# Start-up and forget-gate work of the first layer rearranged: constant loads on another queue, gate weights split in pieces, norm statistics one step earlier, finer waits on the tensor engine

A Trainium2 kernel in raw Bass, reviewed for correctness before it was run.

## The reference

~~~python
import math
import jax, jax.numpy as jnp
from jax import lax
import numpy as np
D_MODEL = 2048
BATCH = 1
SEQ = 256
DEPTH = 2
CHUNK = 64
RMS_EPS = 1e-6
NEG = -1e30
HEAD_DIM_AB = 128
N_HEADS_A = 8
N_HEADS_B = 8
A_LEFT_CHUNKS = 8
A_BAND = A_LEFT_CHUNKS + 1
A_REL_CLIP = 128
B_BLOCK = 128
A_W = N_HEADS_A * HEAD_DIM_AB
B_W = N_HEADS_B * HEAD_DIM_AB
AB_IN = 3 * A_W + 3 * B_W + N_HEADS_B
AB_OUT = A_W + B_W
HEAD_DIM_C = 64
N_Q_HEADS_C = 32
N_KV_HEADS_C = 4
WINDOW_C = 128
C_BAND = WINDOW_C // CHUNK
C_QW = N_Q_HEADS_C * HEAD_DIM_C
C_KVW = N_KV_HEADS_C * HEAD_DIM_C
C_IN = C_QW + 2 * C_KVW
T5_NUM_BUCKETS = 32
T5_MAX_DISTANCE = 128
D_FF = 4 * D_MODEL
kernel_name = "hybrid_chunked_fox_swa_sink_trunk"
def rmsnorm(x, g):
    xf = x.astype(jnp.float32)
    y = xf * lax.rsqrt(jnp.mean(xf * xf, axis=-1, keepdims=True) + RMS_EPS)
    return (y * g.astype(jnp.float32)).astype(x.dtype)
def chunk_band(t, n_band):
    b, s, h, d = t.shape
    nc = s // CHUNK
    tc = t.reshape(b, nc, CHUNK, h, d)
    pad = jnp.zeros((b, n_band - 1, CHUNK, h, d), t.dtype)
    tp = jnp.concatenate([pad, tc], axis=1)
    idx = jnp.arange(nc)[:, None] + jnp.arange(n_band)[None, :]
    band = tp[:, idx].reshape(b, nc, n_band * CHUNK, h, d)
    valid = jnp.repeat(idx >= n_band - 1, CHUNK, axis=1)
    return band, valid
def chunked_relbias_attention(q, k, v, rel_table):
    b, s, h, d = q.shape
    nc = s // CHUNK
    qc = q.reshape(b, nc, CHUNK, h, d)
    kb, valid = chunk_band(k, A_BAND)
    vb, _ = chunk_band(v, A_BAND)
    i = jnp.arange(CHUNK)[:, None]
    j = jnp.arange(A_BAND * CHUNK)[None, :]
    dist = i + (A_BAND - 1) * CHUNK - j
    rel_idx = jnp.clip(dist, -A_REL_CLIP, A_REL_CLIP) + A_REL_CLIP
    bias = jnp.transpose(rel_table[rel_idx], (2, 0, 1)).astype(jnp.float32)
    sc = jnp.einsum('bcqhd,bckhd->bchqk', qc, kb).astype(jnp.float32) * (d ** -0.5) + bias
    sc = jnp.where(valid[None, :, None, None, :], sc, NEG)
    p = jax.nn.softmax(sc, axis=-1).astype(v.dtype)
    o = jnp.einsum('bchqk,bckhd->bcqhd', p, vb)
    return o.reshape(b, s, h, d)
def forgetting_attention(q, k, v, f_logit):
    b, s, h, d = q.shape
    cum = jnp.cumsum(jax.nn.log_sigmoid(f_logit.astype(jnp.float32)), axis=1)
    cum = jnp.transpose(cum, (0, 2, 1))
    outs = []
    for blk in range(s // B_BLOCK):
        q0 = blk * B_BLOCK
        kend = q0 + B_BLOCK
        sc = jnp.einsum('bqhd,bkhd->bhqk', q[:, q0:kend], k[:, :kend]).astype(jnp.float32) * (d ** -0.5)
        sc = sc + cum[:, :, q0:kend, None] - cum[:, :, None, :kend]
        mask = (q0 + jnp.arange(B_BLOCK))[:, None] >= jnp.arange(kend)[None, :]
        sc = jnp.where(mask, sc, NEG)
        p = jax.nn.softmax(sc, axis=-1).astype(v.dtype)
        outs.append(jnp.einsum('bhqk,bkhd->bqhd', p, v[:, :kend]))
    return jnp.concatenate(outs, axis=1)
def t5_bucket(rel):
    nb = T5_NUM_BUCKETS // 2
    max_exact = nb // 2
    ret = jnp.where(rel > 0, nb, 0)
    n = jnp.abs(rel)
    n_f = jnp.maximum(n, 1).astype(jnp.float32)
    large = max_exact + (jnp.log(n_f / max_exact) / math.log(T5_MAX_DISTANCE / max_exact)
                         * (nb - max_exact)).astype(jnp.int32)
    large = jnp.minimum(large, nb - 1)
    return ret + jnp.where(n < max_exact, n, large)
def sliding_sink_gqa(q, k, v, sinks, t5_table):
    b, s, hq, d = q.shape
    hkv = k.shape[2]
    g = hq // hkv
    nc = s // CHUNK
    L = C_BAND * CHUNK
    qc = q.reshape(b, nc, CHUNK, hkv, g, d)
    kb, valid = chunk_band(k, C_BAND)
    vb, _ = chunk_band(v, C_BAND)
    i = jnp.arange(CHUNK)[:, None]
    j = jnp.arange(L)[None, :]
    rel = j - (C_BAND - 1) * CHUNK - i
    bias = jnp.transpose(t5_table[t5_bucket(rel)], (2, 0, 1)).reshape(hkv, g, CHUNK, L)
    sc = jnp.einsum('bcqngd,bclnd->bcngql', qc, kb).astype(jnp.float32) * (d ** -0.5)
    sc = sc + bias.astype(jnp.float32)
    sc = jnp.where(valid[None, :, None, None, None, :], sc, NEG)
    sink = sinks.astype(jnp.float32).reshape(hkv, g, 1, 1)
    m = jnp.maximum(jnp.max(sc, axis=-1, keepdims=True), sink)
    e = jnp.exp(sc - m)
    p = (e / (jnp.sum(e, axis=-1, keepdims=True) + jnp.exp(sink - m))).astype(v.dtype)
    o = jnp.einsum('bcngql,bclnd->bcqngd', p, vb)
    return o.reshape(b, s, hq, d)
def ab_mixer(h, w_in, b_f, rel_table, w_out):
    b, s, _ = h.shape
    proj = jnp.einsum('bsd,de->bse', h, w_in)
    cuts = [A_W, 2 * A_W, 3 * A_W, 3 * A_W + B_W, 3 * A_W + 2 * B_W, 3 * A_W + 3 * B_W]
    qa, ka, va, qb, kb, vb, fb = jnp.split(proj, cuts, axis=-1)
    hd = lambda t, nh: t.reshape(b, s, nh, HEAD_DIM_AB)
    oa = chunked_relbias_attention(hd(qa, N_HEADS_A), hd(ka, N_HEADS_A), hd(va, N_HEADS_A), rel_table)
    ob = forgetting_attention(hd(qb, N_HEADS_B), hd(kb, N_HEADS_B), hd(vb, N_HEADS_B), fb + b_f)
    o = jnp.concatenate([oa.reshape(b, s, A_W), ob.reshape(b, s, B_W)], axis=-1)
    return jnp.einsum('bse,ed->bsd', o, w_out)
def c_mixer(h, w_in, sinks, t5_table, w_out):
    b, s, _ = h.shape
    proj = jnp.einsum('bsd,de->bse', h, w_in)
    q, k, v = jnp.split(proj, [C_QW, C_QW + C_KVW], axis=-1)
    o = sliding_sink_gqa(q.reshape(b, s, N_Q_HEADS_C, HEAD_DIM_C),
                         k.reshape(b, s, N_KV_HEADS_C, HEAD_DIM_C),
                         v.reshape(b, s, N_KV_HEADS_C, HEAD_DIM_C), sinks, t5_table)
    return jnp.einsum('bse,ed->bsd', o.reshape(b, s, C_QW), w_out)
def sqrelu_mlp(h, w1, w2):
    u = jax.nn.relu(jnp.einsum('bsd,df->bsf', h, w1))
    return jnp.einsum('bsf,fd->bsd', u * u, w2)
def setup_inputs(seed: int = 0) -> dict:
    key = jax.random.key(seed)
    ks = jax.random.split(key, 13)
    n_even = (DEPTH + 1) // 2
    n_odd = DEPTH // 2
    nrm = jax.random.normal
    f32 = jnp.float32
    return {
        "x": nrm(ks[0], (BATCH, SEQ, D_MODEL), f32),
        "ab_w_in": nrm(ks[1], (n_even, D_MODEL, AB_IN), f32) * D_MODEL ** -0.5,
        "ab_b_f": 2.0 + 0.1 * nrm(ks[2], (n_even, N_HEADS_B), f32),
        "ab_rel_bias": 0.2 * nrm(ks[3], (n_even, 2 * A_REL_CLIP + 1, N_HEADS_A), f32),
        "ab_w_out": nrm(ks[4], (n_even, AB_OUT, D_MODEL), f32) * AB_OUT ** -0.5,
        "c_w_in": nrm(ks[5], (n_odd, D_MODEL, C_IN), f32) * D_MODEL ** -0.5,
        "c_sinks": 0.5 * nrm(ks[6], (n_odd, N_Q_HEADS_C), f32),
        "c_w_out": nrm(ks[7], (n_odd, C_QW, D_MODEL), f32) * C_QW ** -0.5,
        "t5_bias": 0.2 * nrm(ks[8], (T5_NUM_BUCKETS, N_Q_HEADS_C), f32),
        "norm_gains": 1.0 + 0.05 * nrm(ks[9], (DEPTH, 4, D_MODEL), f32),
        "mlp_w1": nrm(ks[10], (DEPTH, D_MODEL, D_FF), f32) * D_MODEL ** -0.5,
        "mlp_w2": nrm(ks[11], (DEPTH, D_FF, D_MODEL), f32) * D_FF ** -0.5,
    }
def reference(x, ab_w_in, ab_b_f, ab_rel_bias, ab_w_out, c_w_in, c_sinks, c_w_out,
              t5_bias, norm_gains, mlp_w1, mlp_w2):
    for layer in range(DEPTH):
        g = norm_gains[layer]
        li = layer // 2
        h = rmsnorm(x, g[0])
        if layer % 2 == 0:
            y = ab_mixer(h, ab_w_in[li], ab_b_f[li], ab_rel_bias[li], ab_w_out[li])
        else:
            y = c_mixer(h, c_w_in[li], c_sinks[li], t5_bias, c_w_out[li])
        x = x + rmsnorm(y, g[1])
        h = rmsnorm(x, g[2])
        x = x + rmsnorm(sqrelu_mlp(h, mlp_w1[layer], mlp_w2[layer]), g[3])
    return x
_drawn_inputs = setup_inputs
def setup_inputs(seed=0):
    import zlib
    import numpy as np
    out = dict(_drawn_inputs(seed))
    spreads = {}
    factors = {'c_sinks': 8.0}
    for name, (base, spread) in spreads.items():
        noise = np.random.default_rng([zlib.crc32(name.encode()), seed]).standard_normal(out[name].shape)
        drawn = base * np.exp(spread * noise) if base else spread * noise
        out[name] = __import__('jax').numpy.asarray(drawn.astype(out[name].dtype))
    for name, factor in factors.items():
        out[name] = (out[name] * factor).astype(out[name].dtype)
    return out
~~~

## The kernel before

This version passed the check below.

Parts that the change does not touch are left out, as marked.

~~~python
import numpy as np
import concourse.bass as bass
from concourse import mybir
from contextlib import ExitStack
D = 2048
T = 256
P = 128
NT = T // P
KT = D // P
NB = 512
X_COLS = [(0, 256), (256, 512)] + [(c, c + NB) for c in range(NB, D, NB)]
XPARTS = 10
STEPS = 8
KS = KT // STEPS
UNITS = 4
KU = KT // UNITS
KEEP_WARM = {0: 5, 1: 9, 2: 13, 3: 9}
RING = 4
LEAD = 3
CHUNKS = 4
H0, HA, HD0 = 16, 8, 128
H1, HD1 = 32, 64
HPG = 4
EPS = 1e-6
NEG = -1e30
LOWEST = -3e38
RELW = 383
TSLOTS = 4
LAYER0_IN = ["q", "k", "v"] * 4
MLP = (["w1"] * 4 + ["w2"] * 4) * CHUNKS
KINDS = LAYER0_IN + ["o"] * 4 + MLP + ["ckv"] + ["cq"] * 4 + ["o"] * 4 + MLP
B_IN0, B_OUT0, B_MLP0 = 0, 12, 16
B_IN1, B_OUT1, B_MLP1 = 48, 53, 57
ACT_READS = ("q", "k", "v", "ckv", "cq", "w1", "o")
FLIPPED = (0, 3) + tuple(range(B_IN1 + 1, B_OUT1))
DVE_READS = ("w2", "o")
# ... lines 37 to 48 left out
FILL_HT = [F_H0, F_H1, F_H2, F_H3]
# ... lines 50 to 74 left out
LAST = [(0, 0, "dve"), (1, 0, "dve"), (2, 0, "pool"), (0, 1, "dve"), (3, 0, "pool"), (1, 1, "dve"), (2, 1, "pool"), (3, 1, "dve")]
LAST_BY_DVE = [(ch, t) for ch, t, by in LAST if by == "dve"]
LAST_BY_POOL = [(ch, t) for ch, t, by in LAST if by == "pool"]
PAIR = [(0, p) for p in range(6)] + [(1, p) for p in range(6)] + [(0, 6), (0, 7), (1, 6), (1, 7)]
def trunk(nc, x, ab_w_in, ab_b_f, ab_rel, ab_w_out, c_w_in, c_sinks, c_w_out, t5, gains, w1, w2,
          consts, onehot, out):
    f32, f32r = mybir.dt.float32, mybir.dt.float32r
    ALU, ACT = mybir.AluOpType, mybir.ActivationFunctionType
    AX = mybir.AxisListType
    ctx = ExitStack()
    with ctx:
        def sb(name, shape, dt=f32):
            return ctx.enter_context(nc.sbuf_tensor(name, shape, dt))
        def sem(name):
            return ctx.enter_context(nc.semaphore(name))
# ... lines 90 to 123 left out
        NH = H0 + H1
# ... lines 125 to 140 left out
        t5row = p_sb[0:H1, 1, 0:RELW + 1]
        rel_in = pT_sb[:, 0, 0:2 * HA].rearrange("p (a h) -> p a h", a=2)
        t5_in = pT_sb[0:32, 0, 32:64]
        gain_in = pT_sb[0:64, 1, 0:P]
        rel_dram = nc.dram_tensor("rel_rows", (HA, RELW + 1), f32, kind="Internal").ap()
        t5_dram = nc.dram_tensor("t5_rows", (H1, RELW + 1), f32, kind="Internal").ap()
        def bank(name):
            return ctx.enter_context(nc.psum_tensor(name, [P, NB], f32))
        sums = [[bank(f"sums{i}{t}") for t in range(NT)] for i in range(2)]
        tr0 = bank("tr0")
        att = [bank(f"att{i}") for i in range(3)]
        tr = [tr0, att[2]]
        raw_loaded = [sem(f"raw_loaded{u}") for u in range(UNITS)]
        hi_ready, lo_ready, step_done = sem("hi_ready"), sem("lo_ready"), sem("step_done")
        tile0_done, junk_zero = sem("tile0_done"), sem("junk_zero")
        sums_read_act, sums_read_dve = sem("sums_read_act"), sem("sums_read_dve")
        stage_ready = sem("stage_ready")
        tr_filled, tr_read_act, tr_read_dve = sem("tr_filled"), sem("tr_read_act"), sem("tr_read_dve")
        half_loaded = [sem(f"half_loaded{u}") for u in range(2)]
        x_loaded, x_ready = [sem(f"x_loaded{c}") for c in range(len(X_COLS))], sem("x_ready")
        square_done, ssy_summed, root_y, rstdy_ready = sem("square_done"), sem("ssy_summed"), sem("root_y"), sem("rstdy_ready")
        root_x, rstdx_ready, xsq = sem("root_x"), sem("rstdx_ready"), sem("xsq")
        y_zero, y_scaled = sem("y_zero"), sem("y_scaled")
        gain_loaded = sem("gain_loaded")
        ident_loaded, wf_zero, gateT_ready, p_zero = sem("ident_loaded"), sem("wf_zero"), sem("gateT_ready"), sem("p_zero")
        c_loaded, gin_loaded, wf_loaded = sem("c_loaded"), sem("gin_loaded"), sem("wf_loaded")
        gainT_filled, gainT_ready = sem("gainT_filled"), sem("gainT_ready")
        start_own, start_set = sem("start_own"), sem("start_set")
        rel_filled, rel_copied, t5_filled, t5_copied = sem("rel_filled"), sem("rel_copied"), sem("t5_filled"), sem("t5_copied")
        rows_stored = sem("rows_stored")
        table_loaded = [sem(f"table_loaded{i}") for i in range(TSLOTS)]
        table_ready = sem("table_ready")
# ... lines 173 to 204 left out
        def _(sp):
            def load(src, n, slot):
                if isinstance(n, int):
                    if n >= UNITS:
                        sp.wait_ge(lo_ready, 2 * (n - UNITS + 1))
                else:
                    sp.wait_ge(lo_ready, 2 * n - 2 * (UNITS - 1))
                sp.dma_start(raw[:, slot], src.rearrange("(k p) n -> p k n", p=P)).then_inc(raw_loaded[slot], 16)
            def load_step(m):
                k0 = m % 2 * KS
# ... lines 215 to 225 left out
            def load_mlp(layer, b0):
                def chunk(c):
                    for j in range(4):
                        load_block(w1[layer], 0, c * D + j * NB, b0 + 8 * c + j)
                    for j in range(4):
                        load_block(w2[layer], c * D, j * NB, b0 + 8 * c + 4 + j)
                with sp.Fori(0, CHUNKS) as c:
                    chunk(c)
            sp.dma_start(ident[:], consts[:, 0:P]).then_inc(ident_loaded, 16)
            sp.dma_start(gain_in, bass.AP(gains.tensor, gains.offset, [[2 * D, 4], [P, KT], [1, P]])).then_inc(gin_loaded, 16)
            for n, (c0, c1) in enumerate(X_COLS):
                sp.dma_start(xs[:, :, c0:c1], x[0, :, c0:c1].rearrange("(t p) n -> p t n", p=P)).then_inc(x_loaded[n], 16)
                if n < 2:
                    load_step(n)
                elif n == 2:
                    load_step(2)
                    load_step(3)
                else:
                    load(ab_w_in[0, c0:c1, 0:NB], n - 1, n - 1)
            col = {"q": 0, "k": 1, "v": 2}
            for b in range(B_IN0 + 1, B_OUT0):
                g = b // 3
                load_block(ab_w_in[0], 0, (g // 2) * 3072 + col[KINDS[b]] * 1024 + (g % 2) * NB, b)
            load_pair(ab_w_out[0], B_OUT0)
            for j in (2, 3):
                load_block(ab_w_out[0], 0, j * NB, B_OUT0 + j)
            load_mlp(0, B_MLP0)
            for j, col0 in enumerate([D, 0, NB, 2 * NB, 3 * NB]):
                load_block(c_w_in[0], 0, col0, B_IN1 + j)
# ... lines 255 to 258 left out
            for n, (ch, t, by) in enumerate(LAST):
                if by == "dve":
                    sp.wait_ge(x_ready, XPARTS * 3 + LAST_BY_DVE.index((ch, t)) + 1)
                else:
                    sp.wait_ge(last_added, LAST_BY_POOL.index((ch, t)) + 1)
                cs = slice(ch * NB, (ch + 1) * NB)
                sp.dma_start(out[0, t * P:(t + 1) * P, cs], xs[:, t, cs]).then_inc(stored, 16)
            sp.wait_ge(stored, 16 * len(LAST))
        @block.tensor
        def _(pe):
# ... lines 269 to 276 left out
            def step(m, slot, pair, a_hi, a_lo, p):
                pe.wait_ge(lo_ready, m + 1)
                for i in range(KS):
                    k = KS * p + i
                    for t in range(NT):
                        o, ts = sums[pair][t], slice(t * P, (t + 1) * P)
                        pe.matmul(o[:], a_hi[:, k, ts], whi[:, slot, i], start=(k == 0), stop=False)
                        pe.matmul(o[:], a_hi[:, k, ts], wlo[:, slot, i], start=False, stop=False)
                        mm = pe.matmul(o[:], a_lo[:, k, ts], whi[:, slot, i], start=False, stop=(k == KT - 1))
                mm.then_inc(step_done, 1)
            def step_hi_first(i, m, slot, pair, p):
                pe.wait_ge(lo_ready, m + 1)
                pe.wait_ge(tr_read_act, FILL_HT[i] + p + 1)
                for k in range(KS * p, KS * (p + 1)):
                    for t in range(NT):
                        hi = hT_hi[:, k, t * P:(t + 1) * P]
                        pe.matmul(sums[pair][t][:], hi, whi[:, slot, k % KS], start=(k == 0), stop=False)
                        pe.matmul(sums[pair][t][:], hi, wlo[:, slot, k % KS], start=False, stop=False)
                pe.wait_ge(tr_read_dve, FILL_HT[i] + p + 1)
                for k in range(KS * p, KS * (p + 1)):
                    for t in range(NT):
                        mm = pe.matmul(sums[pair][t][:], hT_lo[:, k, t * P:(t + 1) * P], whi[:, slot, k % KS],
                                       start=False, stop=(k == KT - 1))
                mm.then_inc(step_done, 1)
            def last_steps(m, pair):
                pe.wait_ge(lo_ready, m + 2)
                for t in range(NT):
                    o, ts = sums[pair][t], slice(t * P, (t + 1) * P)
                    for p in (STEPS - 2, STEPS - 1):
                        slot = p % RING
# ... lines 307 to 315 left out
            def fill_hT(i, j):
# ... lines 317 to 321 left out
                if f >= 1:
                    pe.wait_ge(tr_read_dve, f if j == 0 else f - 1)
                    pe.wait_ge(tr_read_act, f if j == 0 else f - 1)
                for kk in range(2):
                    for t in range(NT):
# ... lines 327 to 332 left out
            def first_block(b, i):
# ... lines 334 to 339 left out
                if i == 0:
                    warm_up(KEEP_WARM[0])
                for p in range(STEPS):
                    step_hi_first(i, 8 * b + p, p % RING, b % 2, p)
                    if p + 2 < 8:
                        fill_hT(i, p + 2)
            def transpose_stage(f, t, bnk, depth, ready, value, by=None):
                pe.wait_ge(ready, value)
                pe.wait_ge(tr_read_act, f - depth + 1)
                pe.wait_ge(tr_read_dve, f - depth + 1)
                for i in range(4):
                    mm = pe.transpose(bnk[:, i * P:(i + 1) * P], stage[:, t, i * P:(i + 1) * P],
                                      (ident if by is None else by)[:])
                mm.then_inc(tr_filled, 1)
            def scores(h):
                bnk = att[h % 3]
                if h >= 3:
                    pe.wait_ge(o_lo_ready, h - 2)
                if h < H0:
                    g, hh = h // HPG, h % HPG
                    if hh == 0:
                        last = fill_of(3 * g + 1) + 2
                        pe.wait_ge(tr_read_act, last)
                        pe.wait_ge(tr_read_dve, last)
                    rows, q, k = slice(0, P), qT[g % 2][:, hh], kT[g % 2][:, hh]
                else:
                    c = h - H0
                    if c % 8 == 0:
                        last = fill_of(B_IN1 + 1 + c // 8) + 2
                        pe.wait_ge(tr_read_act, last)
                        pe.wait_ge(tr_read_dve, last)
                    rows = slice((c % 2) * HD1, (c % 2 + 1) * HD1)
                    q, k = qT[c // 8 % 2][:, c % 8 // 2], kT[0][:, c // 8]
                with_gate = HA <= h < H0
# ... lines 374 to 410 left out
            def hooks(b, p):
                if b > 0 and KINDS[b - 1] in ("q", "k", "ckv", "cq") and 0 <= p - stage_hook(b - 1) < NT:
                    t = p - stage_hook(b - 1)
                    transpose_stage(fill_of(b - 1) + t, t, tr0, 1, sums_read_act, act_evacs(b - 1) - 1 + t,
                                    flip if b - 1 in FLIPPED else None)
            def plain_block(b, a_hi, a_lo):
                wait_sums_free(b)
                for p in range(STEPS):
                    step(8 * b + p, p % RING, b % 2, a_hi, a_lo, p)
                    hooks(b, p)
                    attend(attention_plan(b, p))
            def gate_logits():
                pe.wait_ge(wf_lo_ready, 1)
                for k in range(KT):
                    o = att[1][:, 0:T]
                    pe.matmul(o, wf_hi[:, k], hT_hi[:, k], start=(k == 0), stop=False)
                    pe.matmul(o, wf_lo[:, k], hT_hi[:, k], start=False, stop=False)
                    mm = pe.matmul(o, wf_hi[:, k], hT_lo[:, k], start=False, stop=(k == KT - 1))
                mm.then_inc(gate_sums, 1)
                pe.wait_ge(gateT_ready, 1)
                for t in range(NT):
                    mm = pe.transpose(att[1][:, t * HA:(t + 1) * HA], gateT[:, t * P:(t + 1) * P], ident[0:HA, 0:HA])
                mm.then_inc(gate_sums, 1)
            def gate_cumsum():
                pe.wait_ge(gate_log, 1)
                for r in (0, 32):
                    pe.matmul(att[1][r:r + HA, 0:P], logf[:, 0], tri[:], start=True, stop=True)
                    pe.matmul(att[1][r:r + HA, P:T], logf[:, 0], ones[:].to_broadcast([P, P]), start=True, stop=False)
                    mm = pe.matmul(att[1][r:r + HA, P:T], logf[:, 1], tri[:], start=False, stop=True)
                mm.then_inc(cum_sums, 1)
            def out_projection(layer, b):
# ... lines 442 to 459 left out
            def mlp(layer, b0):
                f0 = fill_of(b0)
                def chunk(c, later):
                    for j in range(8):
# ... lines 464 to 477 left out
                        for p in range(STEPS if j < 7 else STEPS - 2):
                            if j == 4 and p in (0, 6):
                                n = f0 + 6 if p == 0 else f0 + 8
                                pe.wait_ge(tr_read_act, n + 8 * c)
                                pe.wait_ge(tr_read_dve, n + 8 * c)
                            step(8 * b + p + 64 * c, p % RING, b % 2, *a, p)
# ... lines 484 to 497 left out
            first_block(B_IN0, 0)
            pe.wait_ge(c_loaded, 16 * 6)
            pe.wait_ge(wf_loaded, 16 * 5)
            for k in range(2):
                mm = pe.transpose(att[1][0:HA, k * P:(k + 1) * P], rel_in[:, k], flip[:])
            mm.then_inc(rel_filled, 1)
            pe.wait_ge(gainT_ready, 1)
            pe.matmul(att[0][0:32, 0:RELW + 1], t5_in, hot, start=True, stop=True).then_inc(t5_filled, 1)
            plain_block(1, hT_hi, hT_lo)
            pe.wait_ge(rel_copied, 2)
            gate_logits()
            plain_block(2, hT_hi, hT_lo)
            gate_cumsum()
            for b in range(3, B_OUT0):
                if b == 3:
                    pe.wait_ge(t5_copied, 1)
                    pe.wait_ge(cum_ready, 1)
                plain_block(b, hT_hi, hT_lo)
            out_projection(0, B_OUT0)
            mlp(0, B_MLP0)
            first_block(B_IN1, 2)
            for b in range(B_IN1 + 1, B_OUT1):
                plain_block(b, hT_hi, hT_lo)
            out_projection(1, B_OUT1)
            mlp(1, B_MLP1)
        @block.scalar
        def _(act):
            def split(m, slot, unit, half, n16):
# ... lines 526 to 529 left out
                if not isinstance(m, int) or m >= RING:
                    act.wait_ge(step_done, m - (RING - 1))
                act.activation(whi[:, slot], raw[:, unit, half * KS:(half + 1) * KS], ACT.Copy).then_inc(hi_ready, 1)
            def split_static(m):
                if m < 8 * len(KINDS):
                    split(m, m % RING, m // 2 % UNITS, m % 2, 16 * (m // 8 + 1))
            def scaled(dst, src, rs):
                return act.activation(dst, src, ACT.Copy, scale=rs)
            def evac(b, i):
# ... lines 539 to 546 left out
                for t in range(NT):
                    src, rs = sums[b % 2][t], rstd_x[:, i, t:t + 1]
                    if kind in ("q", "k", "cq"):
                        scaled(stage[:, t], src[:], rs).then_inc(sums_read_act, 1)
                    elif kind == "v":
                        scaled(v[:, b // 3 % 2, t], src[:], rs).then_inc(sums_read_act, 1)
                    else:
                        st = stage[:, t].rearrange("p (n a d) -> p n a d", n=4, a=2)
                        ks = src[:, 0:T].rearrange("p (n d) -> p n d", n=4)
                        for a in range(2):
                            scaled(st[:, :, a], ks, rs)
                        scaled(v[:, 0, t, 0:T], src[:, T:2 * T], rs).then_inc(sums_read_act, 1)
            def square_sums(b, i, j):
                for t in range(NT):
# ... lines 561 to 567 left out
                    act.activation(junk[:], sums[b % 2][t][:], ACT.Square,
                                   accum_out=ss_y[:, i, t, j:j + 1]).then_inc(sums_read_act, 1)
                    if j == 3:
                        root_of_y(i, t)
# ... lines 572 to 588 left out
            def o_hi(h):
# ... lines 590 to 592 left out
                else:
                    rows, k = slice((h % 2) * HD1, (h % 2 + 1) * HD1), (h - H0) // 2
                act.activation(uT_hi[rows, k], att[h % 3][rows, 0:T], ACT.Copy).then_inc(o_hi_ready, 1)
            def attend(plan):
                s, tp, pr = plan
                if s is not None:
                    exps(s)
                if pr is not None:
                    o_hi(pr)
            def read_qk(b, t):
                kind = KINDS[b - 1]
                act.wait_ge(tr_filled, fill_of(b - 1) + t + 1)
                dst, scale = qk_target(b - 1)
                act.activation(dst[:, 0:2, t * P:(t + 1) * P], tr0[:, 0:2 * P].rearrange("p (h q) -> p h q", h=2),
                               ACT.Copy, scale=scale).then_inc(tr_read_act, 1)
            def norm_x_stats(i, p):
                if p in (5, 6):
                    act.activation(y[:, p - 5], xs[:, p - 5], ACT.Square, accum_out=ss_x[:, i, p - 5:p - 4]).then_inc(xsq, 1)
                if p == 7:
                    act.wait_ge(xsq, 2 * (i + 1))
                    act.activation(nrm[:, i, 0, 0], ss_x[:, i], ACT.Sqrt, scale=1.0 / D, bias=eps[:]).then_inc(root_x, 1)
            def read_hT(i, j):
                act.wait_ge(tr_filled, FILL_HT[i] + j + 1)
                for kk in range(2):
                    k = 2 * j + kk
                    a = act.activation(hT_hi[:, k], tr[j % 2][:, kk * T:(kk + 1) * T], ACT.Copy,
                                       scale=gainT[:, i, k:k + 1])
                a.then_inc(tr_read_act, 1)
            def begin_hT(i, b):
                read_hT(i, 0)
                read_hT(i, 1)
                split_static(8 * b + LEAD - 1)
            def first_hook(i, p):
                if p + 2 < 8:
                    read_hT(i, p + 2)
                norm_x_stats(i, p)
                if i and p == 4:
                    load_gain(i)
            def gate():
                act.wait_ge(gate_z, 1)
                act.activation(fz[:, 1], fz[:, 0], ACT.Abs).then_inc(gate_act, 1)
                act.wait_ge(gate_act, 1)
                act.activation(fz[:, 2], fz[:, 1], ACT.Exp, scale=-1.0).then_inc(gate_act, 1)
                act.wait_ge(gate_act, 2)
                act.activation(fz[:, 3], fz[:, 2], ACT.Ln, bias=ones[:]).then_inc(gate_act, 1)
            def load_gain(i):
                if i > 0:
                    if i % 2:
# ... lines 641 to 643 left out
                g = gains[i // 2, 1 + 2 * (i % 2), :]
                act.dma_start(gain_row[:], g.partition_broadcast(P)).then_inc(gain_loaded, 16)
            def root_of_y(i, t):
                act.wait_ge(ssy_summed, NT * i + t + 1)
                act.activation(nrm[:, i, 1, 0, t:t + 1], nrm[:, i, 1, 1, t:t + 1], ACT.Sqrt, scale=1.0 / D, bias=eps[:]) \
                   .then_inc(root_y, 1)
            def last_scale(tile):
                act.wait_ge(rstdy_ready, NT * 3 + tile + 1)
                for ch, t in LAST_BY_POOL:
                    if t == tile:
                        cs = slice(ch * NB, (ch + 1) * NB)
                        act.wait_ge(y_scaled, 8 + 2 * ch + t + 1)
                        act.activation(y[:, t, cs], y[:, t, cs], ACT.Copy, scale=rstd_y[:, 3, t:t + 1]).then_inc(last_scaled, 1)
            def out_projection(layer, b):
                i = 2 * layer
# ... lines 659 to 674 left out
            def prev_evac(b):
                if b > 0 and KINDS[b - 1] not in ("o", "w1", "w2"):
                    evac(b - 1, 0 if b <= B_OUT0 else 2)
            def plain_block(b, i):
                prev_evac(b)
                for p in range(STEPS):
                    split_static(8 * b + p + LEAD)
                    if b in (B_IN0, B_IN1):
                        first_hook(i, p)
                    if b == 2 and p == 1:
                        gate()
                    if b > 0 and KINDS[b - 1] in ("q", "k", "ckv", "cq") and 0 <= p - stage_hook(b - 1) < NT:
                        read_qk(b, p - stage_hook(b - 1))
                    attend(attention_plan(b, p))
            def mlp(layer, b0, i):
                f0 = fill_of(b0)
                def relu(c, j):
                    b = b0 + j
                    act.wait_ge(step_done, 8 * (b + 1) + 64 * c)
# ... lines 694 to 698 left out
                def chunk(c, first, last):
                    for j in range(8):
# ... lines 701 to 705 left out
                        for p in range(STEPS):
# ... lines 707 to 712 left out
                            if 1 <= j <= 4 and p in (2, 3):
# ... lines 714 to 716 left out
                                act.activation(uT_hi[:, 4 * (j - 1):4 * j, t * P:(t + 1) * P],
                                               tr[t][:].rearrange("p (k q) -> p k q", k=4), ACT.Copy).then_inc(tr_read_act, 1)
                    if last:
                        square_y(c, 3)
                def square_y(c, j):
                    for t in range(NT):
# ... lines 723 to 725 left out
                        act.activation(junk[:], y[:, t, j * NB:(j + 1) * NB], ACT.Square,
                                       accum_out=ss_y[:, i, t, j:j + 1]).then_inc(square_done, 1)
                        if j == 3:
                            root_of_y(i, t)
# ... lines 730 to 734 left out
                chunk(CHUNKS - 1, False, True)
            act.wait_ge(gainT_filled, 1)
            act.activation(gainT[:].rearrange("p a k -> p (a k)"), att[0][:, 0:64], ACT.Copy).then_inc(gainT_ready, 1)
            act.wait_ge(gainT_ready, 1)
            read_hT(0, 0)
            split_static(0)
            read_hT(0, 1)
            for m in range(1, LEAD):
                split_static(m)
            for dst, src in [(flip[:], consts[:, P:2 * P]), (tri[:], consts[:, 2 * P:3 * P]),
                             (masks[:], consts[:, 3 * P:9 * P].rearrange("p (m k) -> p m k", m=3)),
                             (pick[:], consts[0:40, 9 * P:9 * P + HA]), (hot, onehot[:, :]), (t5_in, t5[:, :])]:
                act.dma_start(dst, src).then_inc(c_loaded, 16)
            act.dma_start(rel_in[:, 0], ab_rel[0, 129:257, :]).then_inc(wf_loaded, 16)
            act.dma_start(rel_in[:, 1], ab_rel[0, 1:129, :]).then_inc(wf_loaded, 16)
            act.wait_ge(wf_zero, 1)
            act.dma_start(wf[:, :, 0:HA], ab_w_in[0, :, 6144:6152].rearrange("(k p) n -> p k n", p=P)).then_inc(wf_loaded, 16)
            act.dma_start(b_f[:], ab_b_f[0].partition_broadcast(P)).then_inc(wf_loaded, 16)
            act.dma_start(sink[:], c_sinks[0].partition_broadcast(P)).then_inc(wf_loaded, 16)
            load_gain(0)
            plain_block(0, 0)
            act.wait_ge(rel_filled, 1)
            act.activation(relrow[:, P - 1:P - 1 + T], att[1][0:HA, 0:T], ACT.Copy).then_inc(rel_copied, 1)
            act.wait_ge(rel_copied, 1)
            act.activation(relrow[:, 0:P - 1], relrow[:, P - 1:P].to_broadcast([HA, P - 1]), ACT.Copy).then_inc(rel_copied, 1)
            act.wait_ge(t5_filled, 1)
            act.activation(t5row, att[0][0:H1, 0:RELW + 1], ACT.Copy).then_inc(t5_copied, 1)
            act.wait_ge(rel_copied, 2)
            act.wait_ge(t5_copied, 1)
            act.dma_start(rel_dram[:, 0:RELW], relrow[:, 0:RELW]).then_inc(rows_stored, 16)
            act.dma_start(t5_dram[:, 0:RELW], t5row[:, 0:RELW]).then_inc(rows_stored, 16)
            act.wait_ge(wf_loaded, 16 * 5)
            act.activation(wf_hi, wf, ACT.Copy).then_inc(wf_hi_ready, 1)
            plain_block(1, 0)
            act.wait_ge(rows_stored, 32)
            for n in range(TSLOTS):
                load_table(n)
            act.wait_ge(gate_sums, 1)
            act.activation(gateT, att[1][0:HA, 0:T], ACT.Copy).then_inc(gateT_ready, 1)
            plain_block(2, 0)
            act.wait_ge(cum_sums, 1)
            act.wait_ge(start_set, 1)
            act.activation(cum_l[0:HA], att[1][0:HA, 0:T], ACT.Copy)
            act.activation(cum_r[32:32 + HA], att[1][32:32 + HA, 0:T], ACT.Copy).then_inc(cum_ready, 1)
            for b in range(3, B_OUT0):
                plain_block(b, 0)
# ... lines 781 to 791 left out
        def _(dve):
            def split(m, slot, unit, half):
                dve.wait_ge(hi_ready, m + 1)
                dve.tensor_tensor(wlo[:, slot], raw[:, unit, half * KS:(half + 1) * KS],
                                  whi[:, slot].bitcast(f32), ALU.subtract).then_inc(lo_ready, 1)
            def split_static(m):
                if m < 8 * len(KINDS):
                    split(m, m % RING, m // 2 % UNITS, m % 2)
            def scores_max(h):
# ... lines 801 to 816 left out
                else:
                    dve.tensor_scalar(nmx[:, h], mx[:, h], sink[:, h - H0:h - H0 + 1], -1.0, ALU.max, ALU.mult).then_inc(nmx_ready, 1)
            def reciprocal(h):
                dve.wait_ge(exp_done, h + 1)
# ... lines 821 to 829 left out
            def o_lo(h):
# ... lines 831 to 835 left out
                dve.tensor_tensor(uT_lo[rows, k], att[h % 3][rows, 0:T], uT_hi[rows, k].bitcast(f32),
                                  ALU.subtract).then_inc(o_lo_ready, 1)
            def hook(plan, m):
                s, tp, pr = plan
# ... lines 840 to 848 left out
            def read_qk(b, t):
                dve.wait_ge(tr_read_act, fill_of(b - 1) + t + 1)
                dst, scale = qk_target(b - 1)
                dve.tensor_scalar(dst[:, 2:4, t * P:(t + 1) * P], tr0[:, 2 * P:4 * P].rearrange("p (h q) -> p h q", h=2),
                                  scale, None, ALU.mult).then_inc(tr_read_dve, 1)
            def read_hT(i, j):
                dve.wait_ge(tr_read_act, FILL_HT[i] + j + 1)
                for kk in range(2):
                    k = 2 * j + kk
# ... lines 858 to 869 left out
            def first_hook(i, p):
                if p + 2 < 8:
                    read_hT(i, p + 2)
                if i and p == 0:
                    residual(i - 1, 2)
                if i and p == 2:
                    if i % 2:
                        dve.wait_ge(sums_read_dve, dve_evacs(B_OUT0 + 3 if i == 1 else B_OUT1 + 3))
                    else:
                        dve.wait_ge(y_scaled, 8 * (i // 2))
                    residual(i - 1, 3)
                if p == 7:
                    rstd_of_x(i)
            def rstd_of_x(i):
                dve.wait_ge(root_x, i + 1)
                dve.reciprocal(rstd_x[:, i], nrm[:, i, 0, 0]).then_inc(rstdx_ready, 1)
            def scale_sums(b, i, j):
                if j == 0:
                    dve.wait_ge(gain_loaded, 16 * (i + 1))
                if j == 3:
                    sum_squares(i, 0)
# ... lines 891 to 921 left out
            def add_y(i, t, cs):
                dve.scalar_tensor_tensor(xs[:, t, cs], y[:, t, cs], rstd_y[:, i, t:t + 1], xs[:, t, cs],
                                         ALU.mult, ALU.add).then_inc(x_ready, 1)
            def residual(i, ch):
                for t in range(NT):
                    add_y(i, t, slice(ch * NB, (ch + 1) * NB))
            def residual_start(i, t):
                add_y(i, t, slice(0, KS * P))
                add_y(i, t, slice(KS * P, NB))
            def plain_block(b, i):
                for p in range(STEPS):
                    if b > 0 and KINDS[b - 1] in ("q", "k", "ckv", "cq") and 0 <= p - stage_hook(b - 1) < NT:
                        read_qk(b, p - stage_hook(b - 1))
                    hook(attention_plan(b, p), 8 * b + p + LEAD)
                    if b in (B_IN0, B_IN1):
                        first_hook(i, p)
                    if b == 2 and p == 0:
                        gate_logits()
                    if b == 2 and p == 2:
                        gate_log_f()
            def gate_logits():
                dve.wait_ge(gate_sums, 2)
                dve.wait_ge(rstdx_ready, 1)
                dve.wait_ge(wf_loaded, 16 * 5)
                for t in range(NT):
                    a = dve.scalar_tensor_tensor(fz[:, 0, t], att[1][:, t * HA:(t + 1) * HA], rstd_x[:, 0, t:t + 1], b_f[:],
                                                 ALU.mult, ALU.add)
                a.then_inc(gate_z, 1)
            def gate_log_f():
                dve.wait_ge(gate_act, 3)
                dve.wait_ge(gate_z, 1)
                dve.scalar_tensor_tensor(logf[:], fz[:, 0], 0.0, fz[:, 3], ALU.min, ALU.subtract).then_inc(gate_log, 1)
            def out_projection(layer, b):
                i = 2 * layer
# ... lines 956 to 970 left out
            def mlp(layer, b0, i):
# ... lines 972 to 1000 left out
                def chunk(c, first, last):
                    for j in range(8):
# ... lines 1003 to 1012 left out
                        for p in range(STEPS):
# ... lines 1014 to 1018 left out
                            if 1 <= j <= 4 and p in (2, 3):
                                t = p - 2
                                f = f0 + 2 * (j - 1) + t
                                dve.wait_ge(tr_read_act, f + 1 + 8 * c)
                                ks = slice(4 * (j - 1), 4 * j)
                                dve.tensor_tensor(uT_lo[:, ks, t * P:(t + 1) * P], tr[t][:].rearrange("p (k q) -> p k q", k=4),
                                                  uT_hi[:, ks, t * P:(t + 1) * P].bitcast(f32), ALU.subtract).then_inc(tr_read_dve, 1)
                    if last:
                        add_last(3)
# ... lines 1028 to 1041 left out
            dve.memset(cum_r[0:HA], 1.0)
            dve.memset(ones[:], 1.0).then_inc(start_set, 1)
            dve.wait_ge(gainT_ready, 1)
            read_hT(0, 0)
            split_static(0)
            read_hT(0, 1)
            for m in range(1, LEAD):
                split_static(m)
            plain_block(0, 0)
            dve.wait_ge(wf_hi_ready, 1)
            dve.tensor_tensor(wf_lo, wf, wf_hi.bitcast(f32), ALU.subtract).then_inc(wf_lo_ready, 1)
            for b in range(1, B_OUT0):
                plain_block(b, 0)
            out_projection(0, B_OUT0)
            begin_hT(1, B_MLP0)
            mlp(0, B_MLP0, 1)
            begin_hT(2, B_IN1)
            for b in range(B_IN1, B_OUT1):
                plain_block(b, 2)
            out_projection(1, B_OUT1)
            begin_hT(3, B_MLP1)
            mlp(1, B_MLP1, 3)
            add_y(3, 1, slice(0, NB))
            add_y(3, 1, slice(NB, 2 * NB))
            scale_last_y(1)
            dve.wait_ge(y_scaled, 16)
            add_y(3, 1, slice(3 * NB, 4 * NB))
        @block.gpsimd
        def _(pool):
# ... lines 1071 to 1089 left out
            def mlp(layer, i):
                pool.wait_ge(x_ready, XPARTS * (2 * layer + 1))
                pool.wait_ge(xsq, 2 * (i + 1))
                pool.memset(y[:], 0.0).then_inc(y_zero, 1)
                b0 = B_MLP0 if layer == 0 else B_MLP1
                with pool.Fori(0, CHUNKS) as c:
                    for j in range(4):
                        for t in range(NT):
                            pool.wait_ge(sums_read_act, act_evacs(b0 + j) - 1 + t + 8 * c)
                            pool.tensor_tensor(stage[:, t], stage[:, t], stage[:, t], ALU.mult).then_inc(stage_ready, 1)
            pool.memset(wf, 0.0).then_inc(wf_zero, 1)
            pool.wait_ge(c_loaded, 16 * 6)
            pool.wait_ge(start_set, 1)
            for n in range(TSLOTS):
                mask_table(n)
            for h in range(H0):
                if h == HA - 1:
                    pool.wait_ge(cum_ready, 1)
                normalise(h)
            mlp(0, 1)
# ... lines 1110 to 1115 left out
            for n, (ch, t) in enumerate(LAST_BY_POOL):
                cs = slice(ch * NB, (ch + 1) * NB)
                pool.wait_ge(last_scaled, n + 1)
                pool.tensor_tensor(xs[:, t, cs], y[:, t, cs], xs[:, t, cs], ALU.add).then_inc(last_added, 1)
_INS = ["x", "ab_w_in", "ab_b_f", "ab_rel_bias", "ab_w_out", "c_w_in", "c_sinks", "c_w_out", "t5_bias",
        "norm_gains", "mlp_w1", "mlp_w2"]
# ... lines 1122 to 1136 left out
def kernel(**inputs):
# ... lines 1138 to 1142 left out
    for name, a in [(n, np.ascontiguousarray(inputs[n])) for n in _INS] + [("consts", consts), ("onehot", onehot)]:
        arrays[f"in_{name}_dram"] = a
        args.append(nc.dram_tensor(f"in_{name}_dram", a.shape, mybir.dt.from_np(a.dtype), kind="ExternalInput").ap())
    args.append(nc.dram_tensor("out_0_dram", (1, T, D), mybir.dt.float32, kind="ExternalOutput").ap())
# ... lines 1147 to 1150 left out
~~~

## The change

The change shortens the start of the trunk and the gaps around the forget gate. The constant and gate-weight loads move from the scalar engine's queue to the sync engine's, behind the first x and weight loads, and the first gain load is put off until after block 0. The gate weights are split into hi and lo quarters during block 1, the gate transpose moves behind the first step of block 2, and the waits for the attention banks move to the heads that use them. The x statistics run one step earlier, and the first matmul of a normed block starts as soon as its first 128 columns are ready.

~~~diff
--- before.py
+++ after.py
@@ -13,9 +13,9 @@
 STEPS = 8
 KS = KT // STEPS
 UNITS = 4
 KU = KT // UNITS
-KEEP_WARM = {0: 5, 1: 9, 2: 13, 3: 9}
+KEEP_WARM = {0: 1, 1: 9, 2: 13, 3: 9}
 RING = 4
 LEAD = 3
 CHUNKS = 4
 H0, HA, HD0 = 16, 8, 128
@@ -151,8 +151,9 @@
         att = [bank(f"att{i}") for i in range(3)]
         tr = [tr0, att[2]]
         raw_loaded = [sem(f"raw_loaded{u}") for u in range(UNITS)]
         hi_ready, lo_ready, step_done = sem("hi_ready"), sem("lo_ready"), sem("step_done")
+        hT_first = sem("hT_first")
         tile0_done, junk_zero = sem("tile0_done"), sem("junk_zero")
         sums_read_act, sums_read_dve = sem("sums_read_act"), sem("sums_read_dve")
         stage_ready = sem("stage_ready")
         tr_filled, tr_read_act, tr_read_dve = sem("tr_filled"), sem("tr_read_act"), sem("tr_read_dve")
@@ -241,8 +242,18 @@
                     load_step(2)
                     load_step(3)
                 else:
                     load(ab_w_in[0, c0:c1, 0:NB], n - 1, n - 1)
+            for dst, src in [(flip[:], consts[:, P:2 * P]), (tri[:], consts[:, 2 * P:3 * P]),
+                             (masks[:], consts[:, 3 * P:9 * P].rearrange("p (m k) -> p m k", m=3)),
+                             (pick[:], consts[0:40, 9 * P:9 * P + HA]), (hot, onehot[:, :]), (t5_in, t5[:, :])]:
+                sp.dma_start(dst, src).then_inc(c_loaded, 16)
+            sp.dma_start(rel_in[:, 0], ab_rel[0, 129:257, :]).then_inc(wf_loaded, 16)
+            sp.dma_start(rel_in[:, 1], ab_rel[0, 1:129, :]).then_inc(wf_loaded, 16)
+            sp.wait_ge(wf_zero, 1)
+            sp.dma_start(wf[:, :, 0:HA], ab_w_in[0, :, 6144:6152].rearrange("(k p) n -> p k n", p=P)).then_inc(wf_loaded, 16)
+            sp.dma_start(b_f[:], ab_b_f[0].partition_broadcast(P)).then_inc(wf_loaded, 16)
+            sp.dma_start(sink[:], c_sinks[0].partition_broadcast(P)).then_inc(wf_loaded, 16)
             col = {"q": 0, "k": 1, "v": 2}
             for b in range(B_IN0 + 1, B_OUT0):
                 g = b // 3
                 load_block(ab_w_in[0], 0, (g // 2) * 3072 + col[KINDS[b]] * 1024 + (g % 2) * NB, b)
@@ -285,10 +296,13 @@
                         mm = pe.matmul(o[:], a_lo[:, k, ts], whi[:, slot, i], start=False, stop=(k == KT - 1))
                 mm.then_inc(step_done, 1)
             def step_hi_first(i, m, slot, pair, p):
                 pe.wait_ge(lo_ready, m + 1)
-                pe.wait_ge(tr_read_act, FILL_HT[i] + p + 1)
                 for k in range(KS * p, KS * (p + 1)):
+                    if k == 0:
+                        pe.wait_ge(hT_first, i + 1)
+                    else:
+                        pe.wait_ge(tr_read_act, FILL_HT[i] + p + 1)
                     for t in range(NT):
                         hi = hT_hi[:, k, t * P:(t + 1) * P]
                         pe.matmul(sums[pair][t][:], hi, whi[:, slot, k % KS], start=(k == 0), stop=False)
                         pe.matmul(sums[pair][t][:], hi, wlo[:, slot, k % KS], start=False, stop=False)
@@ -352,8 +366,12 @@
                                       (ident if by is None else by)[:])
                 mm.then_inc(tr_filled, 1)
             def scores(h):
                 bnk = att[h % 3]
+                if h == 0:
+                    pe.wait_ge(t5_copied, 1)
+                if h == 1:
+                    pe.wait_ge(cum_ready, 1)
                 if h >= 3:
                     pe.wait_ge(o_lo_ready, h - 2)
                 if h < H0:
                     g, hh = h // HPG, h % HPG
@@ -417,17 +435,20 @@
                 wait_sums_free(b)
                 for p in range(STEPS):
                     step(8 * b + p, p % RING, b % 2, a_hi, a_lo, p)
                     hooks(b, p)
+                    if b == 2 and p == 0:
+                        gate_turn()
                     attend(attention_plan(b, p))
             def gate_logits():
-                pe.wait_ge(wf_lo_ready, 1)
+                pe.wait_ge(wf_lo_ready, UNITS)
                 for k in range(KT):
                     o = att[1][:, 0:T]
                     pe.matmul(o, wf_hi[:, k], hT_hi[:, k], start=(k == 0), stop=False)
                     pe.matmul(o, wf_lo[:, k], hT_hi[:, k], start=False, stop=False)
                     mm = pe.matmul(o, wf_hi[:, k], hT_lo[:, k], start=False, stop=(k == KT - 1))
                 mm.then_inc(gate_sums, 1)
+            def gate_turn():
                 pe.wait_ge(gateT_ready, 1)
                 for t in range(NT):
                     mm = pe.transpose(att[1][:, t * HA:(t + 1) * HA], gateT[:, t * P:(t + 1) * P], ident[0:HA, 0:HA])
                 mm.then_inc(gate_sums, 1)
@@ -508,11 +529,8 @@
             gate_logits()
             plain_block(2, hT_hi, hT_lo)
             gate_cumsum()
             for b in range(3, B_OUT0):
-                if b == 3:
-                    pe.wait_ge(t5_copied, 1)
-                    pe.wait_ge(cum_ready, 1)
                 plain_block(b, hT_hi, hT_lo)
             out_projection(0, B_OUT0)
             mlp(0, B_MLP0)
             first_block(B_IN1, 2)
@@ -605,19 +623,21 @@
                 dst, scale = qk_target(b - 1)
                 act.activation(dst[:, 0:2, t * P:(t + 1) * P], tr0[:, 0:2 * P].rearrange("p (h q) -> p h q", h=2),
                                ACT.Copy, scale=scale).then_inc(tr_read_act, 1)
             def norm_x_stats(i, p):
-                if p in (5, 6):
-                    act.activation(y[:, p - 5], xs[:, p - 5], ACT.Square, accum_out=ss_x[:, i, p - 5:p - 4]).then_inc(xsq, 1)
-                if p == 7:
+                if p in (4, 5):
+                    act.activation(y[:, p - 4], xs[:, p - 4], ACT.Square, accum_out=ss_x[:, i, p - 4:p - 3]).then_inc(xsq, 1)
+                if p == 6:
                     act.wait_ge(xsq, 2 * (i + 1))
                     act.activation(nrm[:, i, 0, 0], ss_x[:, i], ACT.Sqrt, scale=1.0 / D, bias=eps[:]).then_inc(root_x, 1)
             def read_hT(i, j):
                 act.wait_ge(tr_filled, FILL_HT[i] + j + 1)
                 for kk in range(2):
                     k = 2 * j + kk
                     a = act.activation(hT_hi[:, k], tr[j % 2][:, kk * T:(kk + 1) * T], ACT.Copy,
                                        scale=gainT[:, i, k:k + 1])
+                    if k == 0:
+                        a.then_inc(hT_first, 1)
                 a.then_inc(tr_read_act, 1)
             def begin_hT(i, b):
                 read_hT(i, 0)
                 read_hT(i, 1)
@@ -625,10 +645,14 @@
             def first_hook(i, p):
                 if p + 2 < 8:
                     read_hT(i, p + 2)
                 norm_x_stats(i, p)
-                if i and p == 4:
+                if i and p == 3:
                     load_gain(i)
+            def split_gate(n):
+                ks = slice(n * KU, (n + 1) * KU)
+                act.wait_ge(wf_loaded, 16 * 5)
+                act.activation(wf_hi[:, ks], wf[:, ks], ACT.Copy).then_inc(wf_hi_ready, 1)
             def gate():
                 act.wait_ge(gate_z, 1)
                 act.activation(fz[:, 1], fz[:, 0], ACT.Abs).then_inc(gate_act, 1)
                 act.wait_ge(gate_act, 1)
@@ -680,9 +704,11 @@
                 for p in range(STEPS):
                     split_static(8 * b + p + LEAD)
                     if b in (B_IN0, B_IN1):
                         first_hook(i, p)
-                    if b == 2 and p == 1:
+                    if b == 1 and 2 <= p < 6:
+                        split_gate(p - 2)
+                    if b == 2 and p == 2:
                         gate()
                     if b > 0 and KINDS[b - 1] in ("q", "k", "ckv", "cq") and 0 <= p - stage_hook(b - 1) < NT:
                         read_qk(b, p - stage_hook(b - 1))
                     attend(attention_plan(b, p))
@@ -740,19 +766,8 @@
             split_static(0)
             read_hT(0, 1)
             for m in range(1, LEAD):
                 split_static(m)
-            for dst, src in [(flip[:], consts[:, P:2 * P]), (tri[:], consts[:, 2 * P:3 * P]),
-                             (masks[:], consts[:, 3 * P:9 * P].rearrange("p (m k) -> p m k", m=3)),
-                             (pick[:], consts[0:40, 9 * P:9 * P + HA]), (hot, onehot[:, :]), (t5_in, t5[:, :])]:
-                act.dma_start(dst, src).then_inc(c_loaded, 16)
-            act.dma_start(rel_in[:, 0], ab_rel[0, 129:257, :]).then_inc(wf_loaded, 16)
-            act.dma_start(rel_in[:, 1], ab_rel[0, 1:129, :]).then_inc(wf_loaded, 16)
-            act.wait_ge(wf_zero, 1)
-            act.dma_start(wf[:, :, 0:HA], ab_w_in[0, :, 6144:6152].rearrange("(k p) n -> p k n", p=P)).then_inc(wf_loaded, 16)
-            act.dma_start(b_f[:], ab_b_f[0].partition_broadcast(P)).then_inc(wf_loaded, 16)
-            act.dma_start(sink[:], c_sinks[0].partition_broadcast(P)).then_inc(wf_loaded, 16)
-            load_gain(0)
             plain_block(0, 0)
             act.wait_ge(rel_filled, 1)
             act.activation(relrow[:, P - 1:P - 1 + T], att[1][0:HA, 0:T], ACT.Copy).then_inc(rel_copied, 1)
             act.wait_ge(rel_copied, 1)
@@ -762,10 +777,9 @@
             act.wait_ge(rel_copied, 2)
             act.wait_ge(t5_copied, 1)
             act.dma_start(rel_dram[:, 0:RELW], relrow[:, 0:RELW]).then_inc(rows_stored, 16)
             act.dma_start(t5_dram[:, 0:RELW], t5row[:, 0:RELW]).then_inc(rows_stored, 16)
-            act.wait_ge(wf_loaded, 16 * 5)
-            act.activation(wf_hi, wf, ACT.Copy).then_inc(wf_hi_ready, 1)
+            load_gain(0)
             plain_block(1, 0)
             act.wait_ge(rows_stored, 32)
             for n in range(TSLOTS):
                 load_table(n)
@@ -877,9 +891,9 @@
                         dve.wait_ge(sums_read_dve, dve_evacs(B_OUT0 + 3 if i == 1 else B_OUT1 + 3))
                     else:
                         dve.wait_ge(y_scaled, 8 * (i // 2))
                     residual(i - 1, 3)
-                if p == 7:
+                if p == 6:
                     rstd_of_x(i)
             def rstd_of_x(i):
                 dve.wait_ge(root_x, i + 1)
                 dve.reciprocal(rstd_x[:, i], nrm[:, i, 0, 0]).then_inc(rstdx_ready, 1)
@@ -934,12 +948,18 @@
                         read_qk(b, p - stage_hook(b - 1))
                     hook(attention_plan(b, p), 8 * b + p + LEAD)
                     if b in (B_IN0, B_IN1):
                         first_hook(i, p)
-                    if b == 2 and p == 0:
+                    if b == 1 and 2 <= p < 6:
+                        split_gate(p - 2)
+                    if b == 2 and p == 1:
                         gate_logits()
-                    if b == 2 and p == 2:
+                    if b == 2 and p == 3:
                         gate_log_f()
+            def split_gate(n):
+                ks = slice(n * KU, (n + 1) * KU)
+                dve.wait_ge(wf_hi_ready, n + 1)
+                dve.tensor_tensor(wf_lo[:, ks], wf[:, ks], wf_hi[:, ks].bitcast(f32), ALU.subtract).then_inc(wf_lo_ready, 1)
             def gate_logits():
                 dve.wait_ge(gate_sums, 2)
                 dve.wait_ge(rstdx_ready, 1)
                 dve.wait_ge(wf_loaded, 16 * 5)
@@ -1047,10 +1067,8 @@
             read_hT(0, 1)
             for m in range(1, LEAD):
                 split_static(m)
             plain_block(0, 0)
-            dve.wait_ge(wf_hi_ready, 1)
-            dve.tensor_tensor(wf_lo, wf, wf_hi.bitcast(f32), ALU.subtract).then_inc(wf_lo_ready, 1)
             for b in range(1, B_OUT0):
                 plain_block(b, 0)
             out_projection(0, B_OUT0)
             begin_hT(1, B_MLP0)
~~~

## The check

The check is the build for the chip, then a run in the instruction-level simulator with its race detector on. The run must end, and the outputs must be finite and agree with the reference within bounds. The ways it can end:

A. it passes
B. a data race: two accesses to the same memory (SBUF, PSUM or DRAM) that nothing orders, a PSUM bank conflict among them
C. a semaphore race: a wait that different increments can meet, or an increment or clear that is not ordered with a wait and can change what the wait sees
D. deadlock or hang: instructions wait on each other for ever, whether the build finds the cycle, the simulator stops, or the run times out
E. NaN or inf turns up in an output or on the way
F. wrong values: finite, but they differ from the reference by more than the check allows
G. a read of memory that was never written or still holds another tile's data, or an access out of bounds
H. the build refuses the kernel: no space, an operand or instruction that the hardware rules do not allow, or a check of the builder such as low-precision accumulation
I. the chip stops the program with an error

## The review, before the run

**Statistics one step earlier (highest risk).** ACT now squares `xs[:, 0]` into `y[:, 0]` at p == 4.
- `first_hook` calls `read_hT(i, 6)` first, which waits for PE's fill 6. That fill transposes columns 1536 to 1791 of both tiles.
- For i = 0 these columns belong to `X_COLS[4]`, the last x load.
- For i > 0 they need both `residual(i-1, 3)` adds, the last of the ten `x_ready` parts. DVE issues them at p == 2.
- So all of `xs` is final and DVE's last reads of `y` are over. One step earlier still would have failed for i > 0, since fill 5 does not need the `residual(i-1, 3)` adds.
- Pool's clearing of `y` still waits `xsq`.
- `root_x` and `rstd_of_x` both move to p == 6. ACT's split 8b+9 needs `step_done` 8b+6, and PE's step 8b+5 needs a lo split that DVE made at p = 2. No cycle.

**load_gain at p == 3.** It waits for DVE scaling that DVE itself waits on at p == 2, so it is already issued. `load_gain(0)` now follows block 0. `scale_sums` still waits `gain_loaded`.

**hT_first.** `read_hT(i, 0)` runs once for each i = 0..3 on ACT, so the count is i+1 when PE waits i+1. k = 1 and all later k still wait `tr_read_act`. The lo pass still waits `tr_read_dve`. There is one incrementer, in order.

**Loads on SP.**
- There are six `c_loaded` and five `wf_loaded` increments of 16. The waits are for 96 and 80, the full totals.
- `sp.wait_ge(wf_zero, 1)` depends only on Pool's first instruction. The loads before it use units 0 to 3 and do not need these constants, so SP cannot be stuck.
- `rel_in`, `t5_in` and `gain_in` are disjoint parts of `pT_sb`.
- PE and Pool wait `c_loaded`. ACT and DVE wait `wf_loaded` before using the gate weights.

**Gate split.**
- p = 2..5 gives four quarters of `KU` = 4, which covers 16 k.
- ACT raises `wf_hi_ready` to n+1, DVE waits exactly that, and PE waits `wf_lo_ready` 4.
- The lifetime of `wf` now reaches into block 1, where `stage` and `qT[0]` are written. The declarations are not shown.
- `wf` is 2048 floats per partition, while `stage` and one `qT` hold 1024 each. The working version already wrote `y` and loaded `gain_row` while `wf` was live. The large buffers still idle under their own names are `uT_hi`, `uT_lo` and `v`, first written under those names in block 3 or later, behind `gate_sums` and `cum_sums`.

**Bank att[1].**
- The order is: rel transposes, ACT copy (`rel_copied` 2), gate matmuls (`gate_sums` 1), ACT copy (`gateT_ready`), `gate_turn` (`gate_sums` 2), DVE read (`gate_z`), ACT, `gate_log`, cumsum, `cum_ready`, then `scores(1)`. Every hand-over has its wait.
- `att[0]` goes from the t5 matmul through `t5_copied` to `scores(0)`. Before the change both waits stood in front of block 3, so no earlier head uses these banks. Gated heads come after head 1, so `cum_ready` covers them too.

**Deadlock in block 2.**
- ACT copies `gateT` before its block 2.
- PE's step 16 needs lo split 16, which DVE made in block 1 at p = 5. Then `gate_turn` runs.
- DVE's `gate_logits` at p = 1 needs that, beside `rstdx_ready` and `wf_loaded`, which are met by then. ACT's `gate()` at p = 2 needs `gate_z`. DVE's `gate_log_f` at p = 3 needs `gate_act` 3.
- `read_qk` is consistent whether the stage hook is at p = 0, 1 or 2.

**gateT** lives one step longer on PE. ACT's `stage` write was already unordered with its transpose in the passing version, so the two do not overlap.

**Other points.** `KEEP_WARM[0]` only changes a count of filler matmuls. Arithmetic, shapes and dtypes are as before. One semaphore is added.

Least trust: the undisclosed views `hot`, `wf` and `gateT`, whose loads or lifetimes moved.

A 87, B 6, C 1, D 3, E 0.5, F 1, G 1, H 0.4, I 0.1.

Forecast: A.

## The result

The version passed the check.

## Which parts matter

Each of these was run through the same check:

- the change without its part at lines 245 to 356 (from `col = {"q": 0, "k": 1, "v": 2}`) of the kernel before: deadlocked ("DeadlockException: Deadlock detected! / simulate(): machine quiescent with 20 timeline(s) still parked — deadlock: /   core 0 I-12081: parked on SemWait { wait: SyncWait { sync_type: semaphore, id: 104, ant_name: Some("hi_ready"), wait_mode: sem_ge_imm, wait_value: Some(12), wait_reg: None }, receive_overhead_ns: 7 }")
- the change without its part at lines 684 to 767 (from `if b == 2 and p == 1:`) of the kernel before: failed with a data race ("RaceCondition: Single-core race (core 0) / WRITE(flip) without proper synchronization with prior op WRITE(flip) that updates c_loaded to 16, but this WRITE only waited on c_loaded >= 0. Both are SDMA packets (numbered per (queue, engine) ring, over the whole run, in the order their producers registered them): prior is packets on HWDGE queue of SP (qSPDynamicHW) engines 0,1,2,3,4,5,6,7,8,9,10,11,12,13,14,15 (#13 on engine 0); current is packets on HWDGE queue of Activation (qActDynamicHW) engines 0,1,2,3,4,5,6,7,8,9,10,11,12,13,14,15 (#0 on engine 0): dif")

## Why

The version passed. The two left-out runs settle that the moved loads must change at both ends. They test none of the finer orderings, which rest on the code and on the full pass.

**Loads moved from ACT to SP.** `c_loaded` gets six increments of 16 and `wf_loaded` five, and the waits ask for 96 and 80. These are full totals, so the order in which the loads finish does not matter. `sp.wait_ge(wf_zero, 1)` puts the gate weights behind Pool's `memset`.

- Without the part from line 245, which holds SP's new loads, neither queue issues them, and the run deadlocked. On PE, `pe.wait_ge(c_loaded, 16 * 6)` stands after `first_block` and before the transposes that raise `rel_filled`. On ACT, `act.wait_ge(rel_filled, 1)` stands after block 0 and before split 11, the first of block 1. DVE's split 11 (8·1 + 0 + 3) waits `hi_ready` 12, the wait printed. So DVE waits for ACT, ACT for PE, and PE for loads that nobody issues. Only one of the 20 parked timelines is printed; the rest of the chain is read from the code.
- Without the part at lines 684 to 767, ACT kept its loads while SP issued them too. The race names two writes of `flip`, one from each queue.

**Statistics at p == 4.** `first_hook` runs `read_hT(i, p + 2)` before `norm_x_stats`. At p == 4 that is group 6, k = 12 and 13, columns 1536 to 1791. For the first norm (i = 0) these lie in the last x load. For later norms they lie in the last residual chunk, which DVE adds at p == 2. At p == 3 the group ends at column 1535, so the square would read columns that this chain does not cover (not run). PE's own wait is in lines left out.

**hT_first.** The guard `if k == 0:` gives one increment per norm, so the count meets `pe.wait_ge(hT_first, i + 1)` exactly. Every other k waits `tr_read_act`. With `kk == 0` the count would be 8 after the first norm, and the next norm's wait for 2 could pass before ACT wrote column group 0 (not run).

**Gate transpose after step 16.** PE's step 16 needs lo split 16, made by DVE in block 1 at p = 5 (8 + 5 + 3). DVE's `gate_logits`, now at p == 1 of block 2, waits `gate_sums` 2 from `gate_turn`. By then split 20 is issued. Placed after step 21, `gate_turn` would follow a step that needs split 21, which DVE makes at p = 2, behind that same wait: a cycle (not run). This assumes that `hook` makes the split it is handed; its body is left out.

**Gate split.** p = 2 to 5 gives four quarters of `KU` = 4. PE waits `wf_lo_ready` at `UNITS` = 4, on which all sixteen k depend. A wait still at 1 would cover the first quarter alone. PE's step 15 needs split 15, which DVE makes at p = 4 after the second quarter, but nothing printed would order the last two quarters (not run).

**Banks.** `scores(0)` waits `t5_copied` before it overwrites `att[0]`, and `scores(1)` waits `cum_ready` for `att[1]`. Later heads follow in PE's program order, so the gated heads are covered too.

**Not settled.** The declarations behind `wf`, `hot` and `gateT` are left out, so that nothing sharing their memory conflicts under the changed lifetimes is known only from the pass. No run isolates the statistics, `hT_first`, or the bank waits.

## On a chip

The pass says nothing about whether the shorter warm-up (`KEEP_WARM[0]` from 5 to 1) leaves the tensor engine at its half-rate clock for longer: the Trainium skill, "TensorE: Matmul & The Clock Gate", says that the full clock needs about 3.4 µs of sustained activity and that the window's phase varies from run to run. That is a question of speed, not of values, and no timing is shown for it.

## The review in hindsight

The forecast was right. The deciding step was to follow each moved wait to its producer with numbers: "There are six `c_loaded` and five `wf_loaded` increments of 16", column 1536 for fill 6, and split 16 made in block 1 at p = 5. The two left-out runs bear on the first of these, though they do not test the counts: with no loads the run deadlocks, with both sets it races.

One point was thinner than it sounded. The lifetime of `wf` was argued from buffer sizes and from which large buffers were idle under their own names, since the declarations are left out. That makes a harmful alias unlikely but does not exclude it, and the review rightly kept it among the places of least trust. A smaller slip is "ACT and DVE wait `wf_loaded` before using the gate weights": DVE's `split_gate` has no such wait and gets the order through `wf_hi_ready`.

## What to carry to other kernels

When loads move from one queue to another, check both ends: left out of the new queue they starve the waits that count them, and left in the old one as well they race with the copy unless something orders the two. For several loads in flight on one semaphore, check that each wait asks for the full total of all of them, since, by the Trainium skill's "DMA: Bandwidth & Descriptors", an intermediate value does not tell which bytes have landed. In a deadlock report the printed wait may be far from the cause, as `hi_ready` was here, so follow the chain of waits to the increment that is missing or to the cycle.
